# A change to a kernel

A Trainium2 kernel in raw Bass for eight cores. Each change is traced through the code before it is run; then its result is given, and at the end why.

## The inputs

From the reference program:

~~~python
D_MODEL = 1024
BATCH = 16
SEQ = 2048
DEPTH = 4
N_MIXERS = 3
D_FF = 4 * D_MODEL
N_GROUPS = 4
GROUP_DIM = D_MODEL // N_GROUPS
POOL_WINDOWS = (2, 4, 8, 16)
CONV_WIDTH = 31
CONV_PAD = CONV_WIDTH // 2
D_CONV = D_MODEL
NORM_EPS = 1e-6
LN_EPS = 1e-5
RES_SCALE = (2 * DEPTH) ** -0.5
kernel_name = 'hybrid_pool_conv_fourier_encoder'
def setup_inputs(seed: int = 0) -> dict:
    key = jax.random.key(seed)
    keys = iter(jax.random.split(key, 64))
    f32 = jnp.float32
    def dense(shape, fan_in, scale=1.0):
        return jax.random.normal(next(keys), shape, f32) * (scale * fan_in ** -0.5)
    def gain(n):
        return 1.0 + 0.02 * jax.random.normal(next(keys), (n,), f32)
    def bias(n):
        return 0.02 * jax.random.normal(next(keys), (n,), f32)
    inp = {'x': jax.random.normal(next(keys), (BATCH, SEQ, D_MODEL), f32)}
    def mlp_params(i):
        inp[f'l{i}_norm_mlp'] = gain(D_MODEL)
        inp[f'l{i}_mlp_up'] = dense((D_MODEL, D_FF), D_MODEL)
        inp[f'l{i}_mlp_down'] = dense((D_FF, D_MODEL), D_FF, RES_SCALE)
    def pool_params(i):
        inp[f'l{i}_norm_mix'] = gain(D_MODEL)
        inp[f'l{i}_pool_w_in'] = dense((D_MODEL, D_MODEL), D_MODEL)
        inp[f'l{i}_pool_w_group'] = dense((N_GROUPS, GROUP_DIM, GROUP_DIM), GROUP_DIM)
        inp[f'l{i}_pool_scale'] = gain(D_MODEL)
        inp[f'l{i}_pool_w_out'] = dense((D_MODEL, D_MODEL), D_MODEL, RES_SCALE)
        mlp_params(i)
    def conv_params(i):
        inp[f'l{i}_norm_mix'] = gain(D_MODEL)
        inp[f'l{i}_conv_w_in'] = dense((D_MODEL, 2 * D_CONV), D_MODEL)
        inp[f'l{i}_conv_dw'] = dense((CONV_WIDTH, D_CONV), CONV_WIDTH)
        inp[f'l{i}_conv_dw_bias'] = bias(D_CONV)
        inp[f'l{i}_conv_ln_g'] = gain(D_CONV)
        inp[f'l{i}_conv_ln_b'] = bias(D_CONV)
        inp[f'l{i}_conv_w_out'] = dense((D_CONV, D_MODEL), D_CONV, RES_SCALE)
        mlp_params(i)
    def fourier_params(i):
        inp[f'l{i}_norm_mix'] = gain(D_MODEL)
        inp[f'l{i}_fourier_w_in'] = dense((D_MODEL, D_MODEL), D_MODEL)
        inp[f'l{i}_fourier_w_out'] = dense((D_MODEL, D_MODEL), D_MODEL, RES_SCALE)
        mlp_params(i)
    pool_params(0)
    conv_params(1)
    fourier_params(2)
    pool_params(3)
    inp['final_norm'] = gain(D_MODEL)
    return inp
~~~

## The kernel

This version passes the check below. Parts that the changes do not touch are left out, as marked.

~~~python
import math
import numpy as np
import ml_dtypes
import concourse.bass as bass
import concourse.mybir as mybir
from concourse.bass_utils import run_bass_kernel_spmd
F32 = mybir.dt.float32
BF16 = mybir.dt.bfloat16
AF = mybir.ActivationFunctionType
ALU = mybir.AluOpType
POOL_WINDOWS = (2, 4, 8, 16)
CONV_W = 31
CONV_PAD = 15
NORM_EPS = 1e-6
LN_EPS = 1e-5
TT = 512
GRAN = 256
class Cfg:
    def __init__(self, S=2048, D=1024, FF=4096, NSEQ=2, kinds=("pool", "conv", "four", "pool"),
                 layer_ids=None, final=True, SL=512, arena_bytes=220160, dma_scratch=8192):
        self.S, self.D, self.FF, self.NSEQ = S, D, FF, NSEQ
        self.kinds = tuple(kinds)
        self.layer_ids = tuple(layer_ids) if layer_ids is not None else tuple(range(len(kinds)))
        self.final = final
        self.DC = D // 128
        self.GC = self.DC // 4
        self.DG = D // 4
        self.NT = S // TT
# ... lines 29 to 33 left out
def vec_layout(cfg):
    lay, off = {}, 0
    def put(name, n):
        nonlocal off
        lay[name] = off
        off += n
    DC = cfg.DC
    for kind, li in zip(cfg.kinds, cfg.layer_ids):
# ... lines 42 to 54 left out
    for kind, li in zip(cfg.kinds, cfg.layer_ids):
# ... lines 56 to 66 left out
def pack_vecs(cfg, inputs):
    lay, nv = vec_layout(cfg)
    DC = cfg.DC
    V = np.zeros((128, nv), np.float32)
    def colmajor(v):
        return np.asarray(v, np.float32).reshape(DC, 128).T
    for name, off in lay.items():
# ... lines 74 to 89 left out
def const_tables(cfg):
# ... lines 91 to 96 left out
    DG, GC, S, TC, NT = cfg.DG, cfg.GC, cfg.S, cfg.TC, cfg.NT
# ... lines 98 to 111 left out
    def trig(f, tt_, kk):
        return f(2.0 * np.pi * ((np.outer(tt_, kk) % S).astype(np.float64)) / S)
# ... lines 114 to 119 left out
    def chunks(x):
        return x.reshape(x.shape[0] // 128, 128, x.shape[1]).transpose(1, 0, 2).reshape(128, -1)
# ... lines 122 to 126 left out
class Prog:
    ENG = ("pe", "act", "dve", "pool", "sp")
    def __init__(self):
        self.ops = {e: [] for e in self.ENG}
        self.lastw = {}
        self.readers = {}
        self.chan_ops = {}
        self.gcache = {}
        self.seq = 0
# ... lines 136 to 145 left out
        off = ap.offset % pstep if pstep > 0 else ap.offset
# ... lines 147 to 163 left out
    def add(self, eng, build, reads=(), writes=(), chan=None, group=None):
        op = Op()
        op.eng, op.build, op.chan, op.group, op.signal = eng, build, chan, group, False
# ... lines 167 to 169 left out
        def dep(d):
            if d is None:
                return
            if d.chan is None and d.eng == "pe" and eng == "pe" and chan is None:
                return
            if chan is not None and d.chan == chan and d.group == group:
                return
            key = ("c", d.chan) if d.chan else ("e", d.eng)
            cur = deps.get(key)
            if cur is None or d.seq > cur.seq:
                deps[key] = d
# ... lines 181 to 238 left out
    def sem_keys(self):
        keys = [("e", e) for e in self.ENG if any(o.chan is None for o in self.ops[e])]
        keys += [("c", ch) for ch in self.chan_ops]
        return keys
# ... lines 243 to 248 left out
            def body(eng, ops=ops, e=e):
                for op in ops:
                    for key, val in op.waits:
                        eng.wait_ge(sems[key], val)
                    ins = op.build(eng)
                    if op.chan:
                        ins.then_inc(sems[("c", op.chan)], 16)
                    elif op.signal:
                        ins.then_inc(sems[("e", e)], 1)
                if e == "sp":
                    for key, val in final_waits:
                        eng.wait_ge(sems[key], val)
            getattr(block, attr[e])(body)
def al(x, a=GRAN):
    return (x + a - 1) // a * a
class Rot:
    def __init__(self, items):
        self.items = list(items)
        self.i = 0
    def next(self):
        v = self.items[self.i % len(self.items)]
        self.i += 1
        return v
class Builder:
    def __init__(self, cfg):
        self.cfg = cfg
        self.P = Prog()
        self.nc = bass.Bass("TRN2", target_bir_lowering=False, dynamic_dma_scratch_size=cfg.dma_scratch)
        self.out_final = []
    def mm(self, out, lhsT, rhs, start, stop):
        self.P.add("pe", lambda e: e.matmul(out, lhsT, rhs, start=start, stop=stop),
                   reads=[lhsT, rhs], writes=[out])
    def act(self, out, in_, func, bias=None, scale=None, eng="act"):
        reads = [in_]
        kw = {}
        if bias is not None:
            kw["bias"] = bias
            if not isinstance(bias, (int, float)):
                reads.append(bias)
        if scale is not None:
            kw["scale"] = scale
            if not isinstance(scale, (int, float)):
                reads.append(scale)
        self.P.add(eng, lambda e: e.activation(out, in_, func, **kw), reads=reads, writes=[out])
    def tt(self, out, in0, in1, op, eng="dve"):
        self.P.add(eng, lambda e: e.tensor_tensor(out, in0, in1, op), reads=[in0, in1], writes=[out])
    def ts(self, out, in0, s1, op0, s2=None, op1=None, eng="dve"):
        reads = [in0] + [s for s in (s1, s2) if s is not None and not isinstance(s, (int, float))]
        if op1 is None:
            self.P.add(eng, lambda e: e.tensor_scalar(out, in0, s1, None, op0), reads=reads, writes=[out])
        else:
            self.P.add(eng, lambda e: e.tensor_scalar(out, in0, s1, s2, op0, op1), reads=reads, writes=[out])
    def scan(self, out, in0, in1):
        self.P.add("dve", lambda e: e.tensor_tensor_scan(out, in0, in1, 0.0, ALU.add, ALU.subtract),
                   reads=[in0, in1], writes=[out])
    def stt(self, out, in0, scalar, in1, op0, op1, eng="dve"):
        reads = [in0, in1] + ([] if isinstance(scalar, (int, float)) else [scalar])
        self.P.add(eng, lambda e: e.scalar_tensor_tensor(out, in0, scalar, in1, op0, op1),
                   reads=reads, writes=[out])
    def copy(self, out, in_, eng="dve"):
        if eng == "act":
            self.act(out, in_, AF.Copy)
        else:
            self.P.add(eng, lambda e: e.tensor_copy(out, in_), reads=[in_], writes=[out])
    def recip(self, out, in_):
        self.P.add("dve", lambda e: e.reciprocal(out, in_), reads=[in_], writes=[out])
    def memset(self, ap, val, eng="dve"):
        self.P.add(eng, lambda e: e.memset(ap, val), writes=[ap])
    def dma(self, q, chan, group, out, in_, **kw):
        return self.P.add(q, lambda e: e.dma_start(out=out, in_=in_, **kw), reads=[in_], writes=[out],
                          chan=chan, group=group)
    def view(self, off, dtype, dims):
        esz = 2 if dtype == BF16 else 4
        n = 1
        for d in dims:
            n *= d
        nb = n * esz
        assert off % 4 == 0 and nb % 4 == 0, (off, nb)
        assert off + nb <= self.cfg.arena_bytes, ("arena overflow", off, nb, self.cfg.arena_bytes)
        ap = self.arena[:, off // 4:(off + nb) // 4]
        if dtype != F32:
            ap = ap.bitcast(dtype)
        if len(dims) == 2:
            ap = ap.rearrange("p (a b) -> p a b", a=dims[0])
        elif len(dims) == 3:
            ap = ap.rearrange("p (a b c) -> p a b c", a=dims[0], b=dims[1])
        return ap
    def slab_plan(self):
        cfg = self.cfg
        D, DC, FF, SL, S = cfg.D, cfg.DC, cfg.FF, cfg.SL, cfg.S
        W = self.wdram
# ... lines 340 to 342 left out
        def rows(ap):
            return ap.rearrange("(kc p) n -> p kc n", p=128)
# ... lines 345 to 395 left out
    def w_get(self, *key):
        self.w_issue()
        return self.w_map[(self.seq_i,) + key][1]
    def w_release(self, *key):
        slot, _v = self.w_map[(self.seq_i,) + key]
        self.w_free[slot] = True
        self.w_issue()
    def vcol(self, name, c, n=1):
        o = self.vlay[name] + c
        return self.VEC[:, o:o + n]
    class NormState:
        def __init__(self, gname, final=False, seq=0, late=False):
            self.gname, self.final, self.seq, self.late = gname, final, seq, late
            self.pending = []
            self.pooled = set()
            self.xsrc = {}
            self.rsrc = None
            self.deferred = []
            self.done = set()
            self.after = None
            self.dst = {}
            self.pool_tiles = [True] * 4
    def square_sum(self, n, j, c, pooled):
        sl = slice(j * TT, (j + 1) * TT)
        def dst(k):
            if n.late:
                return self.SQT[:, k, :]
            return n.scr[:, k, :] if n.final and j == 3 else self.H[:, k, sl]
# ... lines 424 to 427 left out
        if c == self.cfg.DC - 1:
            if pooled:
# ... lines 430 to 432 left out
                self.copy(hi, self.ACC, eng="pool")
                self.tt(lo, self.ACC, hi, ALU.subtract, eng="pool")
                n.pooled.add(j)
            n.pending.append(j)
    def pre_chunk(self, n, j, c, pooled=True):
        self.square_sum(n, j, c, pooled)
        if n.late:
            sl = slice(j * TT, (j + 1) * TT)
            self.act(self.H[:, c, sl], self.X[:, c, sl], AF.Copy, scale=self.vcol(n.gname, c))
    def emit_pre(self, n, j):
        for c in range(self.cfg.DC):
            self.pre_chunk(n, j, c, False)
    def flush_stats(self, n):
        cfg = self.cfg
        if not n.pending:
            return
        j = n.pending.pop(0)
        sl = slice(j * TT, (j + 1) * TT)
        bank = self.rotS.next()
        if j in n.pooled:
            self.mm(bank, self.ONES, self.HL[0], True, False)
            self.mm(bank, self.ONES, self.HL[1], False, True)
            self.hl_used = False
        else:
            for c in range(cfg.DC):
                if n.late:
                    sq = self.SQT[:, c, :]
                else:
                    sq = n.scr[:, c, :] if n.final and j == 3 else self.H[:, c, sl]
                self.mm(bank, self.ONES, sq, c == 0, c == cfg.DC - 1)
        r = self.RT[j] if n.late or n.final and j < 3 or n.rsrc and j < 2 else bank
        self.act(r, bank, AF.Ln, bias=self.vcol("eps", 0), scale=1.0 / cfg.D)
        self.act(r, r, AF.Exp, scale=-0.5)
        if n.late:
            n.done.add(j)
            return
        if n.final:
            tail = n.after is None and j == cfg.NT - 1
            o = n.dst[j]
            if j < cfg.NT - 1:
                shape = [128, cfg.DC, TT]
                self.tt(o, self.X[:, :, sl], r.unsqueeze(1).broadcast_to(shape), ALU.mult, eng="pool")
                self.tt(o, o, self.vcol(n.gname, 0, cfg.DC).unsqueeze(2).broadcast_to(shape), ALU.mult, eng="pool")
            for c in range(cfg.DC):
                if j == cfg.NT - 1:
                    self.stt(o[:, c, :], self.X[:, c, sl], self.vcol(n.gname, c), r, ALU.mult, ALU.mult)
                if tail and c % 2 == 1 or not tail and c == cfg.DC - 1:
                    c0 = c - 1 if tail else 0
                    self.out_final.append(self.dma(
                        "sp", f"out{j}", ("o", n.seq, j),
                        self.outT[n.seq][c0 * 128:(c + 1) * 128, sl].rearrange("(c p) t -> p c t", p=128),
                        o[:, c0:c + 1, :]))
            if n.after is not None:
                self.load_x_tile(n.seq + 1, j)
            n.done.add(j)
            return
        def scale(c):
            x = n.xsrc[j][:, c, :] if j in n.xsrc else self.X[:, c, sl]
            self.stt(self.H[:, c, sl], x, self.vcol(n.gname, c), r, ALU.mult, ALU.mult)
            if c == cfg.DC - 1:
                n.done.add(j)
        self.dveq += [(scale, c) for c in range(cfg.DC)]
    def fin_hook(self, six, j, dc):
        n = self.nxt
        a = n.after
        if six and (dc == 3 and j in (1, 2) or dc == 7 and j == 3):
            self.flush_stats(n)
            if a is not None and j == 2:
                a.xsrc[2] = n.dst[0]
                self.dma("sp", "xs", ("xs", n.seq), n.dst[0],
                         self.xT[n.seq + 1][:, 2 * TT:3 * TT].rearrange("(c p) t -> p c t", p=128))
        if a is not None:
            if dc == 7 and six and j >= 2:
                self.emit_pre(a, j - 2)
            if dc == 3 and not six and j >= 2:
                self.flush_stats(a)
                if j == 3:
                    self.emit_pre(a, 2)
        if dc == 7 and not six:
            if j == 3:
                self.dve_pop()
            if j == 3 and a is not None:
                a.xsrc[3] = self.w_map[(n.seq + 1, self.cfg.layer_ids[0], "x")][1][0]
                self.emit_pre(a, 3)
                n.dst[3] = a.xsrc[3]
            self.emit_pre(n, j)
    def dve_pop(self, k=None):
        while self.dveq and k != 0:
            f, c = self.dveq.pop(0)
            f(c)
            k = None if k is None else k - 1
    def flush_post(self, n):
        self.flush_stats(n)
        self.dve_pop()
    def flush_now(self):
        self.flush_post(self.cur)
    def load_x_tile(self, s, j):
        sl = slice(j * TT, (j + 1) * TT)
        self.dma("sp", f"xin{j}", ("x", s, j), self.X[:, :, sl],
                 self.xT[s][:, sl].rearrange("(c p) t -> p c t", p=128))
    def _ready(self, n, j, drain=True):
        if n is None:
            return
        if self.h_free:
            self.flush_stats(n)
            if drain:
                self.dve_pop()
            self.emit_pre(n, j)
        else:
            n.deferred.append(j)
    def x_ready(self, j):
        self._ready(self.nxt, j)
    def drain(self, n):
        if n is None:
            return
        assert self.h_free
        while n.deferred:
            self.flush_post(n)
            self.emit_pre(n, n.deferred.pop(0))
    def need_H(self, j):
        n = self.cur
        while j not in n.done:
            assert self.h_free
            if self.dveq:
                self.dve_pop()
            elif n.pending:
                self.flush_post(n)
            elif n.deferred:
                self.emit_pre(n, n.deferred.pop(0))
            else:
                raise AssertionError(("H tile never produced", j))
    def mlp(self, li, order):
        cfg = self.cfg
        DC, SL, NT = cfg.DC, cfg.SL, cfg.NT
        FCS = SL // 128
        nslab = cfg.FF // SL
        assert nslab >= 2
        flex = self.FLEX
        A = [self.view(flex + i * FCS * TT * 2, BF16, (FCS, TT)) for i in range(2)]
        toff = flex + 2 * FCS * TT * 2
        Tr = Rot([self.view(toff + i * TT * 4, F32, (TT,)) for i in range(3)])
        assert toff + 3 * TT * 4 <= self.RT_OFF and nslab == 8
        last = nslab - 2
        steps = [(s, j) for s in range(last) for j in order]
        steps += [(s, j) for j in range(NT) for s in (last, last + 1)]
        def up(i):
            s, j = steps[i]
            wu = self.w_get(li, s)[0]
            sl = slice(j * TT, (j + 1) * TT)
            a = A[i % 2]
            if s == 0:
                self.need_H(j)
            for fc in range(FCS):
                bank = self.rotU.next()
                for kc in range(DC):
                    self.mm(bank, wu[:, kc, fc * 128:(fc + 1) * 128], self.H[:, kc, sl], kc == 0, kc == DC - 1)
                t = Tr.next()
                self.stt(t, bank, 0.0, self.RT[j], ALU.max, ALU.mult)
                self.act(a[:, fc, :], t, AF.Square)
                self.dve_pop(1)
        def down(i):
            s, j = steps[i]
            wd = self.w_get(li, s)[1]
            sl = slice(j * TT, (j + 1) * TT)
            a = A[i % 2]
            for dc in range(DC):
                bank = self.rotD.next()
                for fc in range(FCS):
                    self.mm(bank, wd[:, fc, dc * 128:(dc + 1) * 128], a[:, fc, :], fc == 0, fc == FCS - 1)
                self.tt(self.X[:, dc, sl], self.X[:, dc, sl], bank, ALU.add)
                if dc % 2:
                    self.dve_pop(1)
                if s == nslab - 1 and self.nxt is not None and not self.nxt.final:
                    self.pre_chunk(self.nxt, j, dc, self.nxt.pool_tiles[j])
                if self.nxt is not None and self.nxt.final:
                    if s >= last:
                        self.fin_hook(s == last, j, dc)
                elif s == last and dc == 3 and self.nxt is not None:
                    self.flush_stats(self.nxt)
            if (s, j) == steps[i] and (i + 1 == len(steps) or all(t[0] != s for t in steps[i + 1:])):
                self.w_release(li, s)
        up(0)
        for i in range(len(steps)):
            if i + 1 < len(steps):
                up(i + 1)
            if i == 0 and self.cur.deferred:
                n = self.cur
                t = n.deferred.pop()
                self.flush_stats(n)
                for c in range(DC):
                    self.square_sum(n, t, c, True)
            down(i)
    def pool_layer(self, li):
        cfg = self.cfg
        DC, GC, DG, S, NT = cfg.DC, cfg.GC, cfg.DG, cfg.S, cfg.NT
        PL = 16
        L = PL + S + 8
        off = self.FLEX
        NU = 4
# ... lines 632 to 636 left out
        off = self.FLEX_END - L * 4 - DC * DG * 2
        T = self.view(off, F32, (L,))
        WGT = self.view(off, F32, (DC, DG)); off += L * 4
        WGS = self.view(off, BF16, (DC, DG)); off += DC * DG * 2
        assert off <= self.FLEX_END and self.FLEX + DC * S * 2 + NU * L * 4 <= self.FLEX_END - L * 4 - DC * DG * 2
        (win,) = self.w_get(li, "in")
        if self.fin is None:
            self.dma("sp", "wgt", (li, self.seq_i), WGT, self.wdram[f"l{li}_pool_w_gt"])
        eo = self.vlay["edges"]
        chunks = [g * GC + oc for g in range(3, -1, -1) for oc in range(GC)]
# ... lines 647 to 649 left out
        def stageA(i, tiles):
            ci = chunks[i]
            u = Ub[i % NU]
            for j in tiles:
                self.need_H(j)
                bank = self.rotA.next()
                for kc in range(DC):
                    self.mm(bank, win[:, kc, ci * 128:(ci + 1) * 128], self.H[:, kc, j * TT:(j + 1) * TT],
                            kc == 0, kc == DC - 1)
                self.act(u[:, PL + j * TT:PL + (j + 1) * TT], bank, AF.Copy)
        def stageB(i):
            ci = chunks[i]
# ... lines 662 to 677 left out
            el = self.VEC[:, eo + g * 16:eo + g * 16 + w].rearrange("p (a b) -> p a b", a=2)
            self.tt(ee, ee, el, ALU.mult)
            self.stt(Pm[:, ci, :], tw, 1.0 / w, u[:, PL:PL + S], ALU.mult, ALU.subtract)
        def compose(g):
            bs = []
            for mc in range(GC):
                for nh in range(2):
                    bank = self.rotA.next()
                    for kd in range(GC):
                        self.mm(bank, WGS[:, g * GC + kd, mc * 128:(mc + 1) * 128],
                                wout[:, g * GC + kd, nh * 512:(nh + 1) * 512], kd == 0, kd == GC - 1)
                    bs.append((mc, nh, bank))
            for mc, nh, bank in bs:
                self.act(wout[:, g * GC + mc, nh * 512:(nh + 1) * 512], bank, AF.Copy)
        first = self.seq_i == 0 and li == cfg.layer_ids[0]
        begun = {}
        if self.fin is not None:
            for j in range(NT - 1):
                for i in range(NU):
                    stageA(i, [j])
                if j < 2:
                    self.flush_stats(self.cur)
                    self.dve_pop()
                if j == 0:
                    self.dma("sp", "wgt", (li, self.seq_i), WGT, self.wdram[f"l{li}_pool_w_gt"])
                if j == 1:
                    self.flush_stats(self.fin)
                    self.fin = None
                    self.w_release(li, "x")
            begun = {i: NT - 1 for i in range(NU)}
        elif first:
            for j in range(NT - 1):
                for i in range(NU):
# ... lines 711 to 718 left out
        for i in range(DC):
            stageA(i, range(begun.get(i, 0), NT))
            if i == 0:
                for kc in range(DC):
                    self.act(WGS[:, kc, :], WGT[:, kc, :], AF.Copy, scale=self.vcol(f"l{li}_pool_scale", kc))
            stageB(i)
            if i == 5:
                (wout,) = self.w_get(li, "out")
            if i == 6:
                compose(3)
        for g in (2, 1, 0):
            compose(g)
        self.w_release(li, "in")
        ebanks = [self.rotA.next() for _ in range(6)]
        for n, ci in enumerate(chunks):
            for oc in range(6):
                self.mm(ebanks[oc], wout[:, ci, oc * 128:(oc + 1) * 128], Pm[:, ci, 0:TT], n == 0, n == DC - 1)
        for j in range(NT):
            sl = slice(j * TT, (j + 1) * TT)
            for oc in range(DC):
                if j == 0 and oc < 6:
                    bank = ebanks[oc]
                else:
                    bank = self.rotA.next()
                    for kc in range(DC):
                        self.mm(bank, wout[:, kc, oc * 128:(oc + 1) * 128], Pm[:, kc, sl], kc == 0, kc == DC - 1)
                self.tt(self.X[:, oc, sl], self.X[:, oc, sl], bank, ALU.add)
                if oc == DC - 1:
                    self.flush_stats(self.nxt)
                self.pre_chunk(self.nxt, j, oc)
        self.w_release(li, "out")
    def conv_layer(self, li):
        cfg = self.cfg
        DC, S, NT, D = cfg.DC, cfg.S, cfg.NT, cfg.D
        P8, NQ = 8, 5
        NG, TAU = D // 16, S // P8
        VW = TAU + 4
        base = self.H_OFF
        vp0 = base + DC * S * 2
        for i in range(NG // 2):
            assert base + (i + 1) * 2 * TAU * 4 <= vp0 + (2 * i + 2) * VW * 2
        VP = self.view(vp0, BF16, (NG, VW))
        CP = self.view(base, F32, (NG, TAU))
        r2 = al(vp0 + NG * VW * 2)
        off = r2
        VS = []
        for _i in range(2):
            VS.append(self.view(off, BF16, (P8, TAU))); off += S * 2
        SG = Rot([self.view(off + i * TT * 4, F32, (TT,)) for i in range(2)]); off += 2 * TT * 4
        WSEL = self.view(off, BF16, (NG * NQ, P8)); off += NG * NQ * P8 * 2
        TW = []
        NTW = 9
        for _i in range(NTW):
            TW.append(self.view(off, BF16, (2 * NQ, 16, P8))); off += 2 * NQ * 128 * 2
        SQP = []
        for _i in range(3):
            SQP.append(self.view(off, BF16, (2, 2, TAU))); off += 4 * TAU * 2
        assert off <= self.FLEX_END, (off, self.FLEX_END)
        off = r2
        ST = self.view(off, BF16, (DC, P8, TAU)); off += DC * S * 2
        SP2 = []
        for _i in range(8):
            SP2.append(self.view(off, BF16, (2, TAU))); off += 2 * TAU * 2
        MEAN = self.view(off, F32, (TAU,)); off += TAU * 4
        RSTD = self.view(off, F32, (TAU,)); off += TAU * 4
        MSQ = self.ACC[:, 0:TAU]
        assert off <= self.FLEX_END, (off, self.FLEX_END)
        self.memset(VP[:, :, 0:2], 0.0, eng="pool")
        self.memset(VP[:, :, VW - 2:VW], 0.0, eng="pool")
        self.dma("pool", "wx", (li, self.seq_i), WSEL, self.wdram[f"l{li}_conv_wsel"].rearrange(
            "p (a b) -> p a b", b=P8))
        wo0 = self.w_get(li, "in", 0), self.w_get(li, "in", 1)
        def build(i):
            self.tt(TW[i % NTW], self.MASK.rearrange("p (a b) -> p a b", a=16).unsqueeze(1)
                    .broadcast_to([128, 2 * NQ, 16, P8]),
                    WSEL[:, i * 2 * NQ:(i + 1) * 2 * NQ, :].unsqueeze(2).broadcast_to([128, 2 * NQ, 16, P8]),
                    ALU.mult, eng="pool" if i < NTW or i % 3 == 0 else "dve")
        def glu(c, tiles, pops=0):
            cs = slice((c % 4) * 128, (c % 4 + 1) * 128)
            wv, wgt = [w[:, :, cs] for w in wo0[c // 4]]
            v = VS[c % 2].rearrange("p s t -> p t s")
            for j in tiles:
                sl = slice(j * TT, (j + 1) * TT)
                self.need_H(j)
                bv = self.rotA.next()
                bg = self.rotA.next()
                for kc in range(DC):
                    self.mm(bg, wgt[:, kc, :], self.H[:, kc, sl], kc == 0, kc == DC - 1)
                for kc in range(DC):
                    self.mm(bv, wv[:, kc, :], self.H[:, kc, sl], kc == 0, kc == DC - 1)
                sg = SG.next()
                self.act(sg, bg, AF.Sigmoid)
                self.tt(v[:, j * 64:(j + 1) * 64, :], bv.rearrange("p (t s) -> p t s", s=P8),
                        sg.rearrange("p (t s) -> p t s", s=P8), ALU.mult)
                self.dve_pop(pops)
        def spread(c):
            for g in range(8):
                self.dma("sp", f"vp{c % 2}", (li, self.seq_i, c), VP[:, c * 8 + g, 2:2 + TAU],
                         VS[c % 2][16 * g:16 * g + 16, :, :])
        glu(0, [0, 1])
        self.flush_stats(self.cur)
        glu(0, [2], 2)
        glu(1, range(NT - 1), 2)
# ... lines 822 to 826 left out
        for c in range(2, DC):
# ... lines 828 to 832 left out
            if c % 4 == 3:
                self.w_release(li, "in", c // 4)
        (wout,) = self.w_get(li, "out")
        sbank = self.rotS.next()
        def stats(i):
            sq = SQP[i % 3]
            for h in range(2):
                self.mm(sbank, self.RONE, sq[:, h, :, :], i == 0 and h == 0, i == NG // 2 - 1 and h == 1)
        for i in range(NG // 2):
            bank = self.rotA.next()
            T = TW[i % NTW]
            for h in range(2):
                for q in range(NQ):
                    self.mm(bank[:, h * TAU:(h + 1) * TAU], T[:, h * NQ + q, :, :], VP[:, 2 * i + h, q:q + TAU],
                            q == 0, q == NQ - 1)
            if i + NTW < NG // 2:
                build(i + NTW)
            c2 = CP[:, 2 * i:2 * i + 2, :]
            self.tt(c2, bank.rearrange("p (a b) -> p a b", a=2),
                    self.vcol(f"l{li}_dwb", 2 * i, 2).unsqueeze(2).broadcast_to([128, 2, TAU]), ALU.add)
            self.copy(SQP[i % 3][:, :, 0, :], c2, eng="dve" if i % 4 == 3 else "act")
            self.act(SQP[i % 3][:, :, 1, :], c2, AF.Square)
            if i >= 2:
                stats(i - 2)
        stats(NG // 2 - 2)
        stats(NG // 2 - 1)
        self.ts(MEAN, sbank[:, 0:TAU], 1.0 / D, ALU.mult)
        self.tt(MSQ, MEAN, MEAN, ALU.mult)
        self.stt(RSTD, sbank[:, TAU:2 * TAU], 1.0 / D, MSQ, ALU.mult, ALU.subtract)
        self.act(RSTD, RSTD, AF.Ln, bias=self.vcol("eps", 1))
        self.act(RSTD, RSTD, AF.Exp, scale=-0.5)
        mb = MEAN.unsqueeze(1).broadcast_to([128, 2, TAU])
        rb = RSTD.unsqueeze(1).broadcast_to([128, 2, TAU])
        ebanks = [self.rotA.next() for _ in range(6)] + [self.rotS.next() for _ in range(2)]
        on_pool = range(2, NG // 2, 3)
        for i in on_pool:
            c2 = CP[:, 2 * i:2 * i + 2, :]
            self.tt(c2, c2, mb, ALU.subtract, eng="pool")
            self.tt(c2, c2, rb, ALU.mult, eng="pool")
        for i in range(NG // 2):
            c2 = CP[:, 2 * i:2 * i + 2, :]
            if i not in on_pool:
                self.tt(c2, c2, mb, ALU.subtract)
                self.tt(c2, c2, rb, ALU.mult)
            for h in range(2):
                g = 2 * i + h
                self.act(SP2[i % 8][:, h, :], c2[:, h, :], AF.Silu, bias=self.vcol(f"l{li}_lnb", g),
                         scale=self.vcol(f"l{li}_lng", g))
                c, gg = divmod(g, 8)
                self.dma("sp", f"sp{c % 2}", (li, self.seq_i, c), ST[16 * gg:16 * gg + 16, c, :, :],
                         SP2[i % 8][:, h, :])
            if i % 4 == 3:
                c = i // 4
                for oc in range(DC):
                    self.mm(ebanks[oc], wout[:, c, oc * 128:(oc + 1) * 128], ST[:, c, :, 0:64], c == 0, c == DC - 1)
        for j in range(NT):
            sl = slice(j * TT, (j + 1) * TT)
            for oc in range(DC):
                if j == 0:
                    bank = ebanks[oc]
                else:
                    bank = self.rotA.next()
                    for kc in range(DC):
                        self.mm(bank, wout[:, kc, oc * 128:(oc + 1) * 128], ST[:, kc, :, j * 64:(j + 1) * 64],
                                kc == 0, kc == DC - 1)
                x = self.X[:, oc, sl].rearrange("p (t s) -> p t s", s=P8)
                self.tt(x, x, bank.rearrange("p (s t) -> p t s", s=P8), ALU.add)
                if oc == DC - 1:
                    self.flush_stats(self.nxt)
                self.pre_chunk(self.nxt, j, oc)
        self.w_release(li, "out")
    def four_layer(self, li):
        cfg = self.cfg
        DC, GC, DG, S, NT, D = cfg.DC, cfg.GC, cfg.DG, cfg.S, cfg.NT, cfg.D
        assert GC == 2 and DG == 256 and S == 2048 and D == 1024
        NCOL = DG + 2
        off = self.FLEX
        WAB = self.view(off, BF16, (DC, 4, NCOL))
        QT = self.view(off, BF16, (4, 1026)); off = al(off + DC * 4 * NCOL * 2)
        AB = self.view(off, BF16, (17, 512)); off += 17 * 512 * 2
        A9 = self.view(off, BF16, (9, 128)); off = al(off + 9 * 128 * 2)
        PT = self.view(off, BF16, (5, 1026))
        HEb = [self.view(off + i * 2052, BF16, (1026,)) for i in range(2)]
        HOb = [self.view(off + 4104 + i * 2052, BF16, (1026,)) for i in range(2)]
        off = al(off + 5 * 1026 * 2)
        TB = self.view(off, BF16, (5 * 514 + 12 * 512,))
        CE = TB[:, 0:5 * 514].rearrange("p (a b) -> p a b", a=5)
        CO, SE, SO = [TB[:, 5 * 514 + i * 2048:5 * 514 + (i + 1) * 2048].rearrange("p (a b) -> p a b", a=4)
                      for i in range(3)]
        off = al(off + (5 * 514 + 12 * 512) * 2)
        W9 = self.view(off, BF16, (D,)); off += D * 2
        HX = self.view(off, BF16, (DC, 128)); off += DC * 128 * 2
        assert off <= self.FLEX_END, (off, self.FLEX_END)
        Hc = [self.view(self.H_OFF + kc * S * 2, BF16, (4, 512)) for kc in range(DC)]
        Hf = [self.H[:, kc, :] for kc in range(DC)]
        (wt,) = self.w_get(li, "in")
        (wout,) = self.w_get(li, "out")
        WS = wt
        self.dma("sp", "tab", (li, self.seq_i), TB, self.dtab)
        self.dma("pool", "wx", (li, self.seq_i), W9, self.wdram[f"l{li}_fourier_w_out_x"])
        self.memset(HX, 0.0)
        n = 0
        def evac(out, in_, scale=None):
            nonlocal n
            if n % 2 == 0:
                if scale is None:
                    self.copy(out, in_, eng="act")
                else:
                    self.act(out, in_, AF.Copy, scale=scale)
            elif scale is None:
                self.copy(out, in_, eng="dve")
            else:
                self.ts(out, in_, scale, ALU.mult)
            n += 1
        def compose(dc):
            for g in range(4):
                bank = self.rotA.next()
                for kc in range(GC):
                    self.mm(bank[:, 0:NCOL], wt[:, g * GC + kc, dc * 128:(dc + 1) * 128], self.CSC[:, kc, :],
                            kc == 0, kc == GC - 1)
                self.copy(WAB[:, dc, g, :], bank[:, 0:NCOL], eng="act")
        for j in range(NT - 1):
            self.need_H(j)
# ... lines 956 to 961 left out
        self.tt(HX[:, :, 0], hb, hd, ALU.add)
        self.tt(hd, hb, hd, ALU.subtract)
        self.tt(hb, ha, hc_, ALU.subtract)
        self.tt(ha, ha, hc_, ALU.add)
        self.memset(hc_, 0.0)
        def folds(kc):
            h = Hf[kc]
            he, ho, hc = HEb[kc % 2], HOb[kc % 2], Hc[kc]
            self.tt(he[:, 1:1024], h[:, 1:1024], h[:, 2047:1024:-1], ALU.add)
            self.tt(ho[:, 1:1024], h[:, 1:1024], h[:, 2047:1024:-1], ALU.subtract)
            self.tt(hc[:, 0, 1:512], he[:, 1:512], he[:, 1023:512:-1], ALU.add)
            self.tt(hc[:, 1, 1:512], he[:, 1:512], he[:, 1023:512:-1], ALU.subtract)
            self.tt(hc[:, 2, 1:512], ho[:, 1:512], ho[:, 1023:512:-1], ALU.subtract)
            self.tt(hc[:, 3, 1:512], ho[:, 1:512], ho[:, 1023:512:-1], ALU.add)
        def lhs(u, kc):
            if u == 16:
                return HX[:, kc, :]
            return Hc[kc][:, u // 4, (u % 4) * 128:(u % 4 + 1) * 128]
        def rhs(u, kc):
            o = 0 if (u < 8 or u == 16) else 128
            return WAB[:, kc, :, o:o + 128]
        first = [0, 4, 8, 12, 1, 5, 9, 13]
        banks = [self.rotA.next() for _ in range(6)] + [self.rotS.next() for _ in range(2)]
        for kc in range(DC):
            folds(kc)
            for b, u in zip(banks, first):
                self.mm(b, lhs(u, kc), rhs(u, kc), kc == 0, kc == DC - 1)
        for b, u in zip(banks, first):
            evac(AB[:, u, :], b)
        for u in range(17):
            if u in first:
                continue
            b = self.rotA.next()
            for kc in range(DC):
                self.mm(b, lhs(u, kc), rhs(u, kc), kc == 0, kc == DC - 1)
# ... lines 997 to 1005 left out
        UE, UO, VE, VO = (0, 1, 2, 3, 16), (4, 5, 6, 7), (8, 9, 10, 11), (12, 13, 14, 15)
        def ce_l(g, i):
            return AB[:, UE[i], g * 128:(g + 1) * 128] if g < 4 else A9[:, i, :]
        def co_l(g, i):
            return AB[:, UO[i], g * 128:(g + 1) * 128] if g < 4 else A9[:, 5 + i, :]
# ... lines 1011 to 1038 left out
        def we(g, oc):
            return WS[:, g, oc * 128:(oc + 1) * 128] if g < 4 else W9[:, oc * 128:(oc + 1) * 128]
        for oc in range(DC):
# ... lines 1042 to 1047 left out
        def hcopy(t, c):
            sl = slice(t * TT, (t + 1) * TT)
            self.act(self.H[:, c, sl], self.X[:, c, sl], AF.Copy, scale=self.vcol(n.gname, c))
        def square(t, c):
            self.square_sum(n, t, c, True)
        for half in range(2):
            sl = slice(1 + 512 * half, 513 + 512 * half)
            ta, tb = ((0, 3), (1, 2))[half]
            for oc in range(DC):
# ... lines 1057 to 1070 left out
                else:
                    x, p = self.X[:, oc, 1025:1536], slice(510, None, -1)
                self.tt(x, x, Eb[:, p], ALU.add)
                if both:
                    self.stt(x, Ob[:, p], -2.0, x, ALU.mult, ALU.add)
                else:
                    self.tt(x, x, Ob[:, p], ALU.subtract)
                if half == 1:
                    if oc == 2:
                        self.flush_stats(n)
                        for c in range(DC):
                            square(3, c)
# ... lines 1083 to 1085 left out
                    if oc == 7:
                        self.flush_stats(n)
                hcopy(ta, oc)
                if half == 0 or oc >= 6:
# ... lines 1090 to 1093 left out
    def finish(self, s):
        cfg = self.cfg
        if not cfg.final:
            self.out_final.append(self.dma("sp", "out0", ("o", s), self.outT[s].rearrange("(c p) t -> p c t", p=128),
                                           self.X))
            return
        if self.cur.after is None:
            self.flush_stats(self.cur)
        else:
            self.fin = self.cur
    def build(self):
        cfg = self.cfg
        nc = self.nc
        DC, S, D = cfg.DC, cfg.S, cfg.D
        lay, nv = vec_layout(cfg)
        self.vlay = lay
        xT = nc.dram_tensor("xT", [cfg.NSEQ, D, S], F32, kind="ExternalInput").ap()
        vecs = nc.dram_tensor("vecs", [128, nv], F32, kind="ExternalInput").ap()
        cmat = nc.dram_tensor("cmat", [128, 384], BF16, kind="ExternalInput").ap()
        has_four = "four" in cfg.kinds
        if has_four:
            dftc = nc.dram_tensor("dftc", [128, cfg.GC, cfg.DG + 2], BF16, kind="ExternalInput").ap()
            self.dtab = nc.dram_tensor("dtab", [128, 5 * 514 + 12 * 512], BF16, kind="ExternalInput").ap()
        self.xT = xT
        self.wdram = {}
        for name, shape in weight_names(cfg):
            self.wdram[name] = nc.dram_tensor(name, list(shape), F32, kind="ExternalInput").ap()
        self.outT = nc.dram_tensor("outT", [cfg.NSEQ, D, S], F32, kind="ExternalOutput").ap()
        off = 0
# ... lines 1123 to 1134 left out
        with nc.allow_low_precision("bf16 matmul operands, fp32 accumulation"), \
                nc.sbuf_tensor("arena", [128, cfg.arena_bytes // 4], F32) as arena, \
                nc.psum_tensor("ps", [128, 8, TT], F32) as ps:
            self.arena = arena
            def flexview(off_, dtype, dims):
                return real_view(off_, dtype, dims)
            so = self.SM_OFF
            self.VEC = self.view(so, F32, (nv,)); so += nvb
            CM = self.view(so, BF16, (384,)); so += 768
            self.ONES = CM[:, 0:128]
            self.MASK = CM[:, 128:256]
            self.RONE = CM[:, 256:384]
            if has_four:
                self.CSC = self.view(so, BF16, (cfg.GC, cfg.DG + 2)); so += cfg.GC * (cfg.DG + 2) * 2
            self.ACC = self.view(so, F32, (TT,)); so += TT * 4
            hl = self.view(so, BF16, (2, TT)); so += TT * 4
            self.HL = (hl[:, 0, :], hl[:, 1, :])
            self.hl_used = False
            assert so <= cfg.arena_bytes
            self.X = self.view(self.X_OFF, F32, (DC, S))
            self.H = self.view(self.H_OFF, BF16, (DC, S))
            banks = [ps[:, i, :] for i in range(8)]
            self.banks = banks
            self.rotS = Rot(banks[0:2])
            self.rotA = Rot(banks[2:8])
            self.dveq = []
            self.rotU = Rot(banks[2:5])
            self.rotD = Rot(banks[5:8])
            self.dma("sp", "c0", "c", self.VEC, vecs)
            self.dma("sp", "c0", "c", CM, cmat)
            if has_four:
                self.dma("sp", "c0", "c", self.CSC, dftc)
            self.h_free = True
            self.RT_OFF = self.FLEX + 14336
            self.RT = [self.view(self.RT_OFF + i * TT * 4, F32, (TT,)) for i in range(cfg.NT)]
            self.SQT = self.view(self.RT_OFF + cfg.NT * TT * 4, BF16, (DC, TT))
            ooff = self.RT_OFF + cfg.NT * TT * 4 + DC * TT * 2
            self.W_SLOTS = [self.W_OFF, self.W_OFF + self.W_SLOT, ooff, ooff + self.W_SLOT]
            ooff += 2 * self.W_SLOT
            self.O = [self.view(o, F32, (DC, TT)) for o in (ooff, ooff, self.W_SLOTS[2], self.W_SLOTS[3])]
            assert ooff + DC * TT * 4 <= self.FLEX_END, (ooff, self.FLEX, self.FLEX_END, nv, self.SM_OFF)
            self.plan = self.slab_plan()
            self.w_issued = 0
            NS = Builder.NormState
            norms = []
            for s in range(cfg.NSEQ):
                row = []
                for kind, li in zip(cfg.kinds, cfg.layer_ids):
                    row.append(NS(f"l{li}_norm_mix", seq=s))
                    row.append(NS(f"l{li}_norm_mlp", seq=s, late=True))
                if cfg.final:
# ... lines 1186 to 1201 left out
            self.fin = None
            self.cur = self.nxt = None
            for s in range(cfg.NSEQ):
                self.seq_i = s
                row = norms[s]
                if s == 0 or not cfg.final:
                    for j in range(cfg.NT):
                        self.load_x_tile(s, j)
                        self._ready(row[0], j)
                k = 0
                for kind, li in zip(cfg.kinds, cfg.layer_ids):
                    self.cur, self.nxt = row[k], row[k + 1]
                    if kind == "pool":
                        self.pool_layer(li)
                    elif kind == "conv":
                        self.conv_layer(li)
                    else:
                        self.four_layer(li)
                    k += 1
                    self.cur, self.nxt = row[k], row[k + 1]
                    self.mlp(li, (0, 3, 1, 2) if kind == "four" else tuple(range(cfg.NT)))
                    k += 1
                self.cur, self.nxt = row[k], None
                self.finish(s)
            assert self.w_issued == len(self.plan)
            P = self.P
# ... lines 1228 to 1234 left out
            with contextlib.ExitStack() as es:
                sems = {}
                for k in keys:
                    sems[k] = es.enter_context(nc.semaphore(f"s_{k[0]}_{k[1]}"))
# ... lines 1239 to 1241 left out
_KINDS = ("pool", "conv", "four", "pool")
def make_in_maps(cfg, inputs, x_shards):
# ... lines 1244 to 1255 left out
    for kind, li in zip(cfg.kinds, cfg.layer_ids):
# ... lines 1257 to 1274 left out
        DG = cfg.DG
# ... lines 1276 to 1290 left out
def kernel(**inputs):
    x = np.asarray(inputs["x"], np.float32)
    B, S, D = x.shape
# ... lines 1294 to 1304 left out
~~~

## The check

Each version is built for the chip and then run in the instruction-level simulator with its race detector on. The run must end, and the outputs must be finite and agree with the reference within bounds. A version can fail by a data race, a semaphore race, a deadlock, NaN or inf, wrong values, a read of memory that it has not written, or a refusal by the build. The simulator fills memory that was never written with NaN and refuses most reads of bytes that still belong to an earlier tile.

## Change 1, to the kernel above

~~~diff
--- before.py
+++ after.py
@@ -521,6 +521,10 @@
             f, c = self.dveq.pop(0)
             f(c)
             k = None if k is None else k - 1
+    def act_pop(self):
+        if self.actq:
+            f, j, c = self.actq.pop(0)
+            f(j, c)
     def flush_post(self, n):
         self.flush_stats(n)
         self.dve_pop()
@@ -557,6 +561,8 @@
                 self.dve_pop()
             elif n.pending:
                 self.flush_post(n)
+            elif self.actq:
+                self.act_pop()
             elif n.deferred:
                 self.emit_pre(n, n.deferred.pop(0))
             else:
@@ -590,6 +596,7 @@
                 self.stt(t, bank, 0.0, self.RT[j], ALU.max, ALU.mult)
                 self.act(a[:, fc, :], t, AF.Square)
                 self.dve_pop(1)
+                self.act_pop()
         def down(i):
             s, j = steps[i]
             wd = self.w_get(li, s)[1]
@@ -600,6 +607,7 @@
                 for fc in range(FCS):
                     self.mm(bank, wd[:, fc, dc * 128:(dc + 1) * 128], a[:, fc, :], fc == 0, fc == FCS - 1)
                 self.tt(self.X[:, dc, sl], self.X[:, dc, sl], bank, ALU.add)
+                self.act_pop()
                 if dc % 2:
                     self.dve_pop(1)
                 if s == nslab - 1 and self.nxt is not None and not self.nxt.final:
@@ -778,7 +786,7 @@
         ST = self.view(off, BF16, (DC, P8, TAU)); off += DC * S * 2
         SP2 = []
         for _i in range(8):
-            SP2.append(self.view(off, BF16, (2, TAU))); off += 2 * TAU * 2
+            SP2.append(self.view(off, BF16, (4, TAU // 2))); off += 2 * TAU * 2
         MEAN = self.view(off, F32, (TAU,)); off += TAU * 4
         RSTD = self.view(off, F32, (TAU,)); off += TAU * 4
         MSQ = self.ACC[:, 0:TAU]
@@ -861,46 +869,76 @@
         self.stt(RSTD, sbank[:, TAU:2 * TAU], 1.0 / D, MSQ, ALU.mult, ALU.subtract)
         self.act(RSTD, RSTD, AF.Ln, bias=self.vcol("eps", 1))
         self.act(RSTD, RSTD, AF.Exp, scale=-0.5)
-        mb = MEAN.unsqueeze(1).broadcast_to([128, 2, TAU])
-        rb = RSTD.unsqueeze(1).broadcast_to([128, 2, TAU])
-        ebanks = [self.rotA.next() for _ in range(6)] + [self.rotS.next() for _ in range(2)]
-        on_pool = range(2, NG // 2, 3)
-        for i in on_pool:
-            c2 = CP[:, 2 * i:2 * i + 2, :]
-            self.tt(c2, c2, mb, ALU.subtract, eng="pool")
-            self.tt(c2, c2, rb, ALU.mult, eng="pool")
-        for i in range(NG // 2):
-            c2 = CP[:, 2 * i:2 * i + 2, :]
-            if i not in on_pool:
-                self.tt(c2, c2, mb, ALU.subtract)
-                self.tt(c2, c2, rb, ALU.mult)
-            for h in range(2):
-                g = 2 * i + h
-                self.act(SP2[i % 8][:, h, :], c2[:, h, :], AF.Silu, bias=self.vcol(f"l{li}_lnb", g),
+        HT = TAU // 2
+        NQD = NG // 4
+        n = self.nxt
+        mb, rb = [[v[:, h * HT:(h + 1) * HT].unsqueeze(1).broadcast_to([128, 4, HT]) for h in range(2)]
+                  for v in (MEAN, RSTD)]
+        def quad(h, k):
+            return CP[:, 4 * k:4 * k + 4, h * HT:(h + 1) * HT]
+        def sub(h, k):
+            self.tt(quad(h, k), quad(h, k), mb[h], ALU.subtract)
+        def mul(h, k):
+            self.tt(quad(h, k), quad(h, k), rb[h], ALU.mult)
+        def silu(h, k):
+            buf = SP2[(h * NQD + k) % 8]
+            for m in range(4):
+                g = 4 * k + m
+                self.act(buf[:, m, :], quad(h, k)[:, m, :], AF.Silu, bias=self.vcol(f"l{li}_lnb", g),
                          scale=self.vcol(f"l{li}_lng", g))
                 c, gg = divmod(g, 8)
-                self.dma("sp", f"sp{c % 2}", (li, self.seq_i, c), ST[16 * gg:16 * gg + 16, c, :, :],
-                         SP2[i % 8][:, h, :])
-            if i % 4 == 3:
-                c = i // 4
-                for oc in range(DC):
-                    self.mm(ebanks[oc], wout[:, c, oc * 128:(oc + 1) * 128], ST[:, c, :, 0:64], c == 0, c == DC - 1)
-        for j in range(NT):
-            sl = slice(j * TT, (j + 1) * TT)
+                self.dma("sp", f"sp{h}{c}", (li, self.seq_i),
+                         ST[16 * gg:16 * gg + 16, c, :, h * HT:(h + 1) * HT], buf[:, m, :])
+        def banks8():
+            return [self.rotA.next() for _ in range(6)] + [self.rotS.next() for _ in range(2)]
+        def part(banks, j, c):
             for oc in range(DC):
-                if j == 0:
-                    bank = ebanks[oc]
-                else:
-                    bank = self.rotA.next()
-                    for kc in range(DC):
-                        self.mm(bank, wout[:, kc, oc * 128:(oc + 1) * 128], ST[:, kc, :, j * 64:(j + 1) * 64],
-                                kc == 0, kc == DC - 1)
-                x = self.X[:, oc, sl].rearrange("p (t s) -> p t s", s=P8)
-                self.tt(x, x, bank.rearrange("p (s t) -> p t s", s=P8), ALU.add)
-                if oc == DC - 1:
-                    self.flush_stats(self.nxt)
-                self.pre_chunk(self.nxt, j, oc)
+                self.mm(banks[oc], wout[:, c, oc * 128:(oc + 1) * 128], ST[:, c, :, j * 64:(j + 1) * 64],
+                        c == 0, c == DC - 1)
+        def residual(j, oc, bank):
+            x = self.X[:, oc, j * TT:(j + 1) * TT].rearrange("p (t s) -> p t s", s=P8)
+            self.tt(x, x, bank.rearrange("p (s t) -> p t s", s=P8), ALU.add)
+        def whole(j, oc):
+            bank = self.rotA.next()
+            for kc in range(DC):
+                self.mm(bank, wout[:, kc, oc * 128:(oc + 1) * 128], ST[:, kc, :, j * 64:(j + 1) * 64],
+                        kc == 0, kc == DC - 1)
+            residual(j, oc, bank)
+        eb = banks8()
+        sub(0, 0)
+        sub(0, 1)
+        for k in range(NQD):
+            if k > 1:
+                sub(0, k)
+            mul(0, k)
+            silu(0, k)
+            if k % 2:
+                part(eb, 0, k // 2)
+        for k in range(NQD):
+            if k >= NQD - DC:
+                residual(0, k - NQD + DC, eb[k - NQD + DC])
+            sub(1, k)
+            mul(1, k)
+            silu(1, k)
+        for oc in range(DC):
+            whole(1, oc)
+            self.pre_chunk(n, 0, oc)
+        eb = banks8()
+        for c in range(DC):
+            part(eb, 2, c)
+        for oc in range(DC):
+            residual(2, oc, eb[oc])
+        for oc in range(DC):
+            whole(3, oc)
+            if oc == DC - 1:
+                self.flush_stats(n)
+            self.pre_chunk(n, 1, oc)
         self.w_release(li, "out")
+        def later(j, c):
+            if c == DC - 1:
+                self.flush_stats(n)
+            self.pre_chunk(n, j, c)
+        self.actq = [(later, j, c) for j in (2, 3) for c in range(DC)]
     def four_layer(self, li):
         cfg = self.cfg
         DC, GC, DG, S, NT, D = cfg.DC, cfg.GC, cfg.DG, cfg.S, cfg.NT, cfg.D
@@ -1158,6 +1196,7 @@
             self.rotS = Rot(banks[0:2])
             self.rotA = Rot(banks[2:8])
             self.dveq = []
+            self.actq = []
             self.rotU = Rot(banks[2:5])
             self.rotD = Rot(banks[5:8])
             self.dma("sp", "c0", "c", self.VEC, vecs)
~~~

### Trace

1. Hunks in order.
- `act_pop` is new: it pops one `(f, j, c)` from `self.actq`.
- `need_H` gains an `actq` branch between pending and deferred.
- `up` pops once per `fc`; `down` pops once per `dc`, after the residual add.
- SP2 becomes eight `(4, TAU // 2)` bf16 buffers.
- The conv tail is rewritten by time half h and quad k. It has 16 `sp{h}{c}` channels in one group each, `part`, `residual`, `whole`, and 16 postponed `later` calls.
- `self.actq = []` is added in `build`.

2. Sizes. D=1024, so NG=64, TAU=256, HT=128, NQD=16 and DC=8. An SP2 buffer was 2*256*2=1024 bytes and is now 4*128*2=1024 bytes. The offset still advances `2 * TAU * 2`=1024, so no space changes.

3. Are all CP elements normalised once? For h=0, `sub(0,0)` and `sub(0,1)` come before the loop, and `if k > 1` covers 2..15. `mul(0,k)` runs for 0..15. For h=1, sub and mul run for every k. Quad 15 covers groups 60..63. Each `mb[h]` and `rb[h]` slices its own half and broadcasts to [128,4,128], which matches `quad`. All operands are fp32 in SBUF, start at partition 0 and run on the vector engine, so they are legal. The in-place output has the same pattern as its input. MEAN and RSTD are fully written before, by `ts` and by Exp.

4. Does silu land in the right place? k=0 gives g=0..3, c=0, gg=0..3; k=1 gives g=4..7, gg=4..7; k=15 gives c=7, gg=4..7. The destination `ST[16gg:16gg+16, c, :, h*128:(h+1)*128]` holds 16*8*128=16384 elements, and `buf[:, m, :]` holds 128*128=16384. Source partition p maps to (p//8, p%8), as in the old 256-wide transfer. Could the destination's second dim step partitions, which the Trainium skill's DMA page says mis-addresses? It steps 256 elements inside one partition; only dim 0 moves partitions. The source takes its partitions from dim 0 too. Runs are 256 bytes on both sides.

5. SP2 reuse. The index is `(h*16+k)%8`. h=0,k=8 rewrites buffer 0, last read by DMAs on `sp00`. h=1,k=0 rewrites buffer 0, read at h=0,k=8 on `sp04`. `dma` passes `reads=[in_]`, so the ACT write has a dependency on that channel. Could a wait for a whole group include a DMA that itself needs the waiting op? Group `sp{h}{c}` ends at k=2c+1, while the earliest reuse is at k=2c+8. All its members are emitted earlier, so there is no cycle.

6. Group semantics. `if chan is not None and d.chan == chan and d.group == group: return` drops dependencies inside a group. The eight members write disjoint 16-partition blocks of one c and h, so no order is needed. The Trainium skill's DMA page says that in-flight DMAs sharing a semaphore can fill each other's counts, so only the full group count is safe. `part(eb,0,c)` is emitted after all eight, when k is odd. A group-end wait and a latest-member wait therefore have the same number, 128 for the first sequence. The second sequence uses group `(li, 1)` on the same channels; the part of `add` that orders groups is left out and is not guessed at. Within one sequence the new channels carry only one group, which is simpler than before.

7. ST halves. A row of ST is 512 bytes per s and a half is 256 bytes. `r2` is aligned to 256, so h=1 writes do not share a granule with h=0. Even a coarser extent would only add waits. j=0,1 read columns 0..127 (h=0); j=2,3 read 128..255 (h=1). `whole(1)`, `part(eb,2,...)` and `whole(3)` come after all DMAs. RAW dependencies then exist on each `sp{h}{c}` channel, because each c slice is its own operand.

8. PSUM banks. The first `banks8` takes six rotA and two rotS banks. `sbank` may be among them, but its readers (MEAN and RSTD) are emitted before the first `part`. Each bank has its own group, c==0 starting and c==7 stopping, so interleaving over oc clears no other group's bits. `residual(0, k-8)` for k=8..15 drains oc 0..7. `whole(1,0)` then takes the first rotA bank, drained at k=8. The second `banks8` again names eight distinct banks. `residual(2, oc)` empties them all before `whole(3)`. Matmul writes and vector reads go through `add`, so the same-bank WAR is recorded. It closes.

9. Residual count: tile 0 in the h=1 loop, 1 in `whole(1)`, 2 by `residual(2)`, 3 in `whole(3)`. Each is done once for all eight oc. `pre_chunk(n,0,oc)` follows tile 0's complete residual.

10. H and SQT overlap CP. CP is 64 KiB from H_OFF, and H is its first 32 KiB. The first `pre_chunk` is emitted after the last silu(1,15), so the WAR from Silu reads is visible to the tracker. No later op reads CP.

11. Pooled sums and HL. ACC and HL exist once. Is HL overwritten before its flush? Tile 0 ends with pending=[0]. At `whole(3,7)` `flush_stats` pops 0 before `pre_chunk(n,1,7)`, giving pending=[1]. ACC was MSQ, which is read before this.

12. MLP trips. `up(0)`: `need_H(0)` is done. Four pops run `later(2,0..3)`. `up(1)`: `need_H(1)` finds pending=[1] and flushes it into RT[1] before the stt reads it. Four pops run `later(2,4..7)`; at c=7 the flush finds nothing pending and tile 2 becomes pending. `down(0)`: eight pops run `later(3,0..7)`; at c=7 tile 2 is flushed, then 3 pends. `up(2)` has tile 2 done; `up(3)` flushes tile 3. The queue is empty after `down(0)`, and HL is never overwritten unflushed.

13. Does postponing read changed X? `down(0)` changes X tile 0 only; `later` reads tiles 2 and 3. `down(2)` comes later. `n` is conv's `self.nxt`, which is the MLP's `self.cur`, so `done` belongs to the right state. `if i == 0 and self.cur.deferred` is considered after `up(1)`, with later(2) complete; no printed conv line adds to `deferred`.

14. Does SQT or RT collide with the MLP? A takes 8192 bytes and Tr 6144, ending at FLEX+14336=RT_OFF. RT and SQT lie above it, and the slots begin after SQT. The flush uses rotS (banks 0,1), while `up` uses 2..4 and `down` 5..7.

15. Other layers. `actq` starts as `[]` before any layer and is drained each time, so extra `act_pop` calls do nothing. The 14 additional semaphores against the 256 on the core, of which some are reserved, leave room for the names printed.

16. Weighing. No fault was found. The riskiest new accesses are the postponed tiles' ACC/HL use and the RT reads, closed by `flush_stats` at c == DC-1 and by the pending branch of `need_H`. The second is ST half writes under one group per channel, closed by each group ending before its first reader. The left-out group handling in `add` is the remaining uncertainty. The forecast is a pass.

Verdict before the run: it passes the check (chance of passing: 84 in 100).

### Result

The version passed the check. It also gave the right result on a Trainium2 chip.

## Why change 1 passed

A near version failed with a semaphore race:

~~~text
SemaphoreRace: SP (I-46396) increments semaphore 121:s_c_sp0 from 128 to 144 and is not ordered after PE (I-4192)'s wait for it >= 128, which can be met by SP (I-46363) (incremented it to 16), SP (I-46365) (incremented it to 32), SP (I-46367) (incremented it to 48), SP (I-46369) (incremented it to 64), SP (I-46371) (incremented it to 80), SP (I-46373) (incremented it to 96), SP (I-46375) (incremented it to 112), SP (I-46377) (incremented it to 128) and also by SP (I-46365) (incremented it to 32), SP (I-46367) (incremented it to 48), SP (I-46369) (incremented it to 64), SP (I-46371) (incremented it to 80), SP (I-46373) (incremented it to 96), SP (I-46375) (incremented it to 112), SP (I-46377) [cut]
~~~

From that version to this one:

~~~diff
--- before.py
+++ after.py
@@ -888,5 +888,5 @@
                          scale=self.vcol(f"l{li}_lng", g))
                 c, gg = divmod(g, 8)
-                self.dma("sp", f"sp{c % 2}", (li, self.seq_i, h, c),
+                self.dma("sp", f"sp{h}{c}", (li, self.seq_i),
                          ST[16 * gg:16 * gg + 16, c, :, h * HT:(h + 1) * HT], buf[:, m, :])
         def banks8():
~~~

The easiest place to break was the completion count of the ST transfers. SP2 still has eight buffers, but each now holds four groups, so with `SP2[(h * NQD + k) % 8]` a reuse comes eight quads later, which is four values of c. In the near version `sp{c % 2}` came back after two.

Nothing therefore held c=2's first transfer on `sp0` until all eight of c=0 had landed. The message shows this: SP (I-46396) takes `s_c_sp0` from 128 to 144 with no order after PE (I-4192)'s wait for 128, which different sets of increments can meet. PE could read ST before one c=0 block arrived. That I-46396 is c=2's first transfer is likely; the message does not name c.

`f"sp{h}{c}"` gives each half and c its own channel: eight transfers, 8*16=128 per sequence, all issued before the matching `part`. The detector's rule comes from the message; that in-flight DMAs sharing a semaphore can fill each other's counts comes from the Trainium skill's DMA page.

The earlier passing kernel also used `sp{c % 2}`. There `SP2[i % 8]` held two groups, so Silu for c=2 had to wait for c=0's transfers before rewriting their buffers. Across sequences the order comes from buffer reuse: seq 1's input comes from `self.xT[1]`, and `load_x_tile` writes it over X only after seq 0's final norm has read the X that seq 0's `part` matmuls helped to build.

The trace in hindsight. The forecast was right. Step 6 decided it, with one group per channel within a sequence and a count of 128. It did not compare the SP2 reuse distance, four values of c, with the old channel period of two, so it did not show why the channel names had to change. It left reuse by the second sequence to the hidden part of `add`; the result settles that doubt for the simulator.

Step 14's phrase "the slots begin after SQT" is shown for only two of the four; the others are `self.W_OFF` and `self.W_OFF + self.W_SLOT`, whose place is in left-out lines.

Step 10's heading, that SQT overlaps CP, and step 7's "would only add waits" rested on left-out offsets and left-out tracker code.

To carry over. When a change makes staging buffers of a DMA ring hold the data of more transfers, compare how many transfer groups pass before a buffer is reused with how many pass before a completion semaphore is reused. If the semaphore returns first, check what orders its next increment after the earlier count is complete.
